# A change to a kernel

A Trainium2 kernel in Tile. Each change is traced through the code before it is run; then its result is given, and at the end why.

## The inputs

From the reference program:

~~~python
D_MODEL = 1024
BATCH = 1
SEQ = 512
DEPTH = 1
GRID_W = 64
CTX_LEN = 256
N_GROUPS = 4
GROUP_W = D_MODEL // N_GROUPS
GROUP_HEADS = 4
HEAD_DIM = GROUP_W // GROUP_HEADS
NA_WIN_H = 8
NA_WIN_W = 16
DN_CONV_K = 5
DN_CHUNK = 64
DIFF_DIM = HEAD_DIM // 2
Q_BLOCK = 128
FT_DIM = GROUP_W // GROUP_HEADS
N_EXPERTS = 16
EC_FACTOR = 2
D_EXPERT = 2 * D_MODEL
ROPE_BASE = 10000.0
RMS_EPS = 1e-6
IN_WIDTHS = (GROUP_W, GROUP_W, GROUP_W, 3 * GROUP_W, 2 * GROUP_HEADS, 2 * GROUP_HEADS, GROUP_W, GROUP_W, GROUP_W, GROUP_W, GROUP_W)
IN_W = 11 * GROUP_W + 4 * GROUP_HEADS
F32 = jnp.float32
kernel_name = 'hybrid_parallel_group_dit_block'
_drawn_inputs = setup_inputs
def setup_inputs(seed: int = 0) -> dict:
    key = jax.random.key(seed)
    ks = jax.random.split(key, 24)
    nrm = lambda k, shape, s: jax.random.normal(k, shape, F32) * s
    H = GROUP_HEADS
    a_init = jax.random.uniform(ks[9], (DEPTH, 2, H), F32, 1.0, 16.0)
    dt_init = jnp.exp(jax.random.uniform(ks[10], (DEPTH, 2, H), F32, math.log(1e-3), math.log(1e-1)))
    return {
        'x': nrm(ks[0], (BATCH, SEQ, D_MODEL), 1.0),
        'c': nrm(ks[1], (BATCH, D_MODEL), 1.0),
        'ctx': nrm(ks[2], (BATCH, CTX_LEN, D_MODEL), 1.0),
        'c_ctx': nrm(ks[3], (D_MODEL,), 1.0),
        'w_mod': nrm(ks[4], (DEPTH, D_MODEL, 6 * D_MODEL), 0.5 * D_MODEL ** -0.5),
        'b_mod': nrm(ks[5], (DEPTH, 6 * D_MODEL), 0.01),
        'norm1_g': 1.0 + nrm(ks[6], (DEPTH, D_MODEL), 0.02),
        'w_in': nrm(ks[7], (DEPTH, D_MODEL, IN_W), D_MODEL ** -0.5),
        'na_rpb': nrm(ks[8], (DEPTH, H, 2 * NA_WIN_H - 1, 2 * NA_WIN_W - 1), 0.02),
        'dn_conv_w': nrm(ks[11], (DEPTH, DN_CONV_K, 3 * GROUP_W), DN_CONV_K ** -0.5),
        'dn_a_log': jnp.log(a_init),
        'dn_dt_bias': dt_init + jnp.log(-jnp.expm1(-dt_init)),
        'dn_norm_g': 1.0 + nrm(ks[12], (DEPTH, HEAD_DIM), 0.02),
        'df_lambda': nrm(ks[13], (DEPTH, 4, DIFF_DIM), 0.1),
        'df_norm_g': 1.0 + nrm(ks[14], (DEPTH, HEAD_DIM), 0.02),
        'ft_w': nrm(ks[15], (DEPTH, GROUP_W, GROUP_W), GROUP_W ** -0.5),
        'w_out': nrm(ks[16], (DEPTH, D_MODEL, D_MODEL), D_MODEL ** -0.5),
        'norm2_g': 1.0 + nrm(ks[17], (DEPTH, D_MODEL), 0.02),
        'w_router': nrm(ks[18], (DEPTH, D_MODEL, N_EXPERTS), D_MODEL ** -0.5),
        'w_gate': nrm(ks[19], (DEPTH, N_EXPERTS, D_MODEL, D_EXPERT), D_MODEL ** -0.5),
        'w_up': nrm(ks[20], (DEPTH, N_EXPERTS, D_MODEL, D_EXPERT), D_MODEL ** -0.5),
        'w_down': nrm(ks[21], (DEPTH, N_EXPERTS, D_EXPERT, D_MODEL), D_EXPERT ** -0.5),
        'final_norm_g': 1.0 + nrm(ks[22], (D_MODEL,), 0.02),
    }
def setup_inputs(seed=0):
    import zlib
    import numpy as np
    out = dict(_drawn_inputs(seed))
    spreads = {}
    factors = {'b_mod': 5.43,
     'norm1_g': 8.0,
     'na_rpb': 135.398,
     'dn_a_log': 2.995,
     'dn_norm_g': 8.0,
     'df_lambda': 4.35,
     'df_norm_g': 59.219,
     'norm2_g': 8.0,
     'final_norm_g': 23.624}
    for name, (base, spread) in spreads.items():
        noise = np.random.default_rng([zlib.crc32(name.encode()), seed]).standard_normal(out[name].shape)
        drawn = base * np.exp(spread * noise) if base else spread * noise
        out[name] = jnp.asarray(drawn.astype(out[name].dtype))
    for name, factor in factors.items():
        out[name] = (out[name] * factor).astype(out[name].dtype)
    return out
~~~

## The kernel

This version passes the check below. Parts that the changes do not touch are left out, as marked.

~~~python
import itertools
import numpy as np
import concourse.bass as bass
from concourse import mybir
F32 = mybir.dt.float32
I32 = mybir.dt.int32
F32R = mybir.dt.float32r
AF = mybir.ActivationFunctionType
ALU = mybir.AluOpType
AX = mybir.AxisListType
PSUM = bass.MemoryType.PSUM
D = 1024
S = 512
L = 256
T = S + L
NT = T // 128
NE = 16
CAP = 64
FE = 2048
H = 4
DH = 64
GW = 64
EPS = 1e-6
LAM_INIT = 0.8 - 0.6 * 1.0
NEG = -1.0e30
PA, RA, RB = 2, 9, 9
FNA, FDF = (1, 1), (1, 1)
def bc(ap, shape):
    return ap.to_broadcast(shape)
def build(tc, I, out, dbg=None, stop=None):
    nc = tc.nc
    V, A, G, SY = nc.vector, nc.scalar, nc.gpsimd, nc.sync
    pinned = [False]
    class PE:
        @staticmethod
        def matmul(*args, **kw):
            r = nc.tensor.matmul(*args, **kw)
            return tc.keep_in_program_order(r) if pinned[0] else r
        @staticmethod
        def transpose(*args, **kw):
            r = nc.tensor.transpose(*args, **kw)
            return tc.keep_in_program_order(r) if pinned[0] else r
    dbg = dbg or {}
    uid = [0]
    def tl(pool, shape, tag, dt=F32):
        uid[0] += 1
        return pool.tile(shape, dt, name=f"{tag}_{uid[0]}", tag=tag)
    def dump(name, ap, sl=slice(None)):
        if name in dbg:
            SY.dma_start(dbg[name][sl], ap)
    def rsqrt(pool, src, scale, eps, key=""):
        shp = list(src.shape)
        one = shp[1:] == [1]
        t = tl(pool, shp, "rs_t" + key)
        V.tensor_scalar(t, src, scale, eps, op0=ALU.mult, op1=ALU.add)
        yi = tl(pool, shp, "rs_i" + key, I32)
        V.tensor_scalar(yi, t.bitcast(I32), 1, None, op0=ALU.logical_shift_right)
        yj = tl(pool, shp, "rs_j" + key, I32)
        V.tensor_scalar(yj, yi, -1.0, float(0x5F3759DF), op0=ALU.mult, op1=ALU.add)
        V.tensor_scalar(t, t, -0.5, None, op0=ALU.mult)
# ... lines 61 to 73 left out
    with contextlib.ExitStack() as es:
        en = es.enter_context
        const = en(tc.tile_pool(name="const", bufs=1))
        ps = en(tc.tile_pool(name="ps", bufs=1, space=PSUM))
        def pa():
            uid[0] += 1
            return ps.tile([128, 512], F32, name=f"pa_{uid[0]}", tag="pa", bufs=PA)
        def pd():
            uid[0] += 1
            return ps.tile([128, 512], F32, name=f"pd_{uid[0]}", tag="pd")
        def pe():
            uid[0] += 1
            return ps.tile([128, 512], F32, name=f"pe_{uid[0]}", tag="pe")
        alt = itertools.cycle((pd, pe))
        def pde():
            return next(alt)()
        def pb():
            uid[0] += 1
            return ps.tile([128, 1024], F32, name=f"pb_{uid[0]}", tag="pb", bufs=2)
        def load(pool, name, shape, q=None):
            t = tl(pool, shape, name)
            (q or SY).dma_start(t, I[name])
            return t
        def rhalf(c):
            return slice(c * 64, c * 64 + 64)
        sm = en(tc.tile_pool(name="sm", bufs=1))
        mp = en(tc.tile_pool(name="mp", bufs=1))
        hp = en(tc.tile_pool(name="hp", bufs=1))
        w4p = en(tc.tile_pool(name="w4p", bufs=2))
        dr = en(tc.tile_pool(name="dr", bufs=1, space=bass.MemoryType.DRAM))
        rp1_es = en(contextlib.ExitStack())
        con2 = rp1_es.enter_context(tc.tile_pool(name="con2", bufs=1))
        cc = load(con2, "cc", [128, 8, 2])
        ident = load(const, "ident", [128, 128])
        sel = load(const, "sel", [128, 2])
        selb = load(const, "selb", [128, 128])
# ... lines 110 to 118 left out
        def stg(shape, nm, dt=F32):
            uid[0] += 1
            return mp.tile(shape, dt, name=f"{nm}_{uid[0]}", tag="mx", bufs=4)
        def w4(which, shape, nm, dt=F32):
            uid[0] += 1
            return w4p.tile(shape, dt, name=f"{nm}_{uid[0]}", tag=f"w{which}")
        hx_es = en(contextlib.ExitStack())
        hx = hx_es.enter_context(tc.tile_pool(name="hx", bufs=2, side="right"))
        def x12(shape, nm, dt=F32):
            uid[0] += 1
            return hx.tile(shape, dt, name=f"{nm}_{uid[0]}", tag="hx")
        hh6 = hp.tile([128, 6, T], F32R, name="hh6", tag="H")
        hh2 = con2.tile([128, 2, T], F32R, name="hh2", tag="hh2")
        hh = lambda k: hh6[:, k] if k < 6 else hh2[:, k - 6]
        hl2 = [x12([128, 4, T], "hl", F32R) for _ in range(2)]
        hl = lambda k: hl2[k // 4][:, k % 4]
        def mod_block(*args):
            for mm in mod_steps(*args):
                pass
            return mm
        def mod_steps(cb, wfn, msalloc, ps_, m2=None, m5=None):
            pm = ps_()
            for kk in range(2):
                if kk:
                    yield mm.ins
                for g2_ in range(2):
                    w = wfn(cb, kk, g2_)
                    for gi in range(2):
                        g = 2 * g2_ + gi
                        mm = PE.matmul(pm[32 * g:32 * g + 32], lhsT=sp[:, kk * 4 + g, :], rhs=w[:, gi * 512:(gi + 1) * 512],
                                  start=kk == 0, stop=kk == 1, tile_position=(0, 32 * g))
            ms = msalloc([128, 512], "ms")
            A.activation(ms, pm, AF.Copy)
            yield mm.ins
            cols = slice(cb * 512, (cb + 1) * 512)
            if cb in (4, 5):
# ... lines 155 to 159 left out
            elif cb in (10, 11):
# ... lines 161 to 163 left out
                PE.matmul(pr[hs], lhsT=selb[:, hs], rhs=ms, start=True, stop=False)
                PE.matmul(pr[hs], lhsT=ident[hs, hs], rhs=m5[hs], start=False, stop=True)
                A.activation(m5[hs], pr[hs], AF.Copy)
            else:
# ... lines 168 to 170 left out
                V.tensor_tensor(mcol[:, cb * 4:cb * 4 + 4, :], pc[:, 0:8].rearrange("p (a b) -> p a b", b=2),
                                bc(bcol[:, cb * 4:cb * 4 + 4].unsqueeze(2), [128, 4, 2]), op=ALU.add)
            yield mm.ins
        LAT, CTX = slice(L, T), slice(0, L)
        def win_raw(g, m, kh):
            raw = w4("A", [128, 4, 128] if kh is not None else [128, 8, 128], "wr")
            SY.dma_start(raw, I["win"][2 * g + m] if kh is None else I["win"][2 * g + m][:, 4 * kh:4 * kh + 4])
            return raw
        def win_parts(raw):
            wh = w4("B", list(raw.shape), "wh", F32R)
            wl = w4("C", list(raw.shape), "wl", F32R)
            A.activation(wh, raw, AF.Copy)
            G.tensor_tensor(wl, raw, wh.bitcast(F32), op=ALU.subtract)
            return wh, wl
        def win(g, m, kh=None):
            return win_parts(win_raw(g, m, kh))
        def proj_ct(w, ts, p, kh=None):
            wh, wl = w
            k0 = 4 * kh if kh else 0
            for k in range(k0, 8 if kh != 0 else 4):
                PE.matmul(p, lhsT=wh[:, k - k0], rhs=hh(k)[:, ts], start=k == 0, stop=False)
                PE.matmul(p, lhsT=wh[:, k - k0], rhs=hl(k)[:, ts], start=False, stop=False)
                PE.matmul(p, lhsT=wl[:, k - k0], rhs=hh(k)[:, ts], start=False, stop=k == 7)
            return p
        with tc.tile_pool(name="st", bufs=1) as st:
# ... lines 196 to 202 left out
            for i in range(6):
                junk = w4("A", [128, D], "junk")
                A.activation(junk, xa_[:, i], AF.Square, accum_out=ssq[:, i:i + 1])
            r1 = [rsqrt(st, ssq[:, i:i + 3], 1.0 / D, EPS, f"x{i}") for i in (0, 3)]
            def x_tile(i):
                r = r1[i // 3][:, i % 3:i % 3 + 1]
                if i % 2:
                    G.tensor_scalar(xa_[:, i], xa_[:, i], r, 0.0, op0=ALU.mult, op1=ALU.add)
                else:
                    V.tensor_scalar(xa_[:, i], xa_[:, i], r, None, op0=ALU.mult)
                pt = pb()
                for k in range(8):
                    PE.transpose(pt[:, k * 128:(k + 1) * 128], xa_[:, i, k * 128:(k + 1) * 128], ident)
                ptv = pt.rearrange("p (a b) -> p a b", b=128)
                V.tensor_copy(hT[:, 0:4, i * 128:(i + 1) * 128], ptv[:, 0:4])
                A.activation(hT[:, 4:8, i * 128:(i + 1) * 128], ptv[:, 4:8], AF.Copy)
            wmt = {}
            def wm_load(cb):
                for kk in range(2):
                    uid[0] += 1
                    wmt[cb, kk] = st.tile([128, 2048], F32, name=f"wm_{uid[0]}", tag="wm", bufs=6)
                    SY.dma_start(wmt[cb, kk], I["wmod"][cb, kk])
            def wraw(b):
                raw = stg([128, 4, 128], "wraw")
                SY.dma_start(raw, I["win"][6 + b][:, 0:4])
                return raw
# ... lines 229 to 236 left out
            def mod(cb):
                return mod_block(cb, lambda cb, kk, g: wmt[cb, kk][:, g * 1024:(g + 1) * 1024], lambda sh, nm: tl(st, sh, nm), pde)
            def modulate(q):
                kq = slice(4 * q, 4 * q + 4)
                V.scalar_tensor_tensor(a1[:, kq], mcol[:, 8 + 4 * q:12 + 4 * q, :], 1.0, bc(g1[:, kq].unsqueeze(2), [128, 4, 2]), op0=ALU.add, op1=ALU.mult)
                for k in range(4 * q, 4 * q + 4):
                    for ts, c in ((LAT, 0), (CTX, 1)):
                        A.activation(hh(k)[:, ts], hT[:, k, ts], AF.Identity, bias=mcol[:, k, c:c + 1], scale=a1[:, k, c:c + 1])
                    V.tensor_scalar(hT[:, k, L:T], hT[:, k, L:T], a1[:, k, 0:1], mcol[:, k, 0:1], op0=ALU.mult, op1=ALU.add)
                    V.tensor_scalar(hT[:, k, 0:L], hT[:, k, 0:L], a1[:, k, 1:2], mcol[:, k, 1:2], op0=ALU.mult, op1=ALU.add)
                    (G if k % 2 else V).tensor_tensor(hl(k), hT[:, k], hh(k).bitcast(F32), op=ALU.subtract)
            def first_half(b):
                w = win_parts(raws[b])
                p = pa() if b < 2 else pb()
                half.append((p[:, 0:512], p[:, 512:768] if b >= 2 else None))
                proj_ct(w, LAT, half[b][0], 0)
                if b >= 2:
                    proj_ct(w, CTX, half[b][1], 0)
# ... lines 255 to 270 left out
        rp1 = rp1_es.enter_context(tc.tile_pool(name="rp1", bufs=1))
        rp_es = en(contextlib.ExitStack())
        rp = rp_es.enter_context(tc.tile_pool(name="rp", bufs=1))
        def w3(shape, nm, tag="X"):
            uid[0] += 1
            return rp.tile(shape, F32, name=f"{nm}_{uid[0]}", tag=tag, bufs=2)
        def bd(shape, nm, dt=F32):
            uid[0] += 1
            return rp.tile(shape, dt, name=f"{nm}_{uid[0]}", tag="bd", bufs=3)
        def slot8(i, shape, nm):
            uid[0] += 1
            return rp.tile(shape, F32, name=f"{nm}_{uid[0]}", tag=f"b{i}", bufs=1)
        cs = tl(rp1, [128, 6, 772], "C")
        convw = load(con2, "convw", [128, 6, 5])
        NX = 776
# ... lines 286 to 304 left out
        def tcol(p):
            return p * 128 if p < 2 else 260 + (p - 2) * 128
# ... lines 307 to 359 left out
        V.tensor_scalar(den, ex, 2.0, None, op0=ALU.add)
        V.reciprocal(den, den)
        V.tensor_tensor(z, ex, den, op=ALU.mult)
        V.tensor_tensor(z2, z, z, op=ALU.mult)
# ... lines 364 to 367 left out
        V.tensor_tensor(pol, pol, z, op=ALU.mult)
        V.tensor_scalar(xa, xa, 0.0, None, op0=ALU.max)
        V.scalar_tensor_tensor(pol, pol, 2.0, xa, op0=ALU.mult, op1=ALU.add)
# ... lines 371 to 376 left out
        V.tensor_scalar(bx, bx, 1.0, None, op0=ALU.add)
        be = tl(con2, [128, 2, 6, 4], "be")
# ... lines 379 to 396 left out
        A2 = rp1.tile([128, 4, 2, 8, 64], F32, name="A2", tag="C")
        LT = tl(rp1, [128, 2, 6, 4, 64], "LT")
        for p in range(6):
# ... lines 400 to 417 left out
            E = gm
# ... lines 419 to 450 left out
        TB = slot8(6, [128, 1536], "TB")
# ... lines 452 to 481 left out
        def inverse(n):
            pp = ((0, 1), (1, 0), (2, 5), (3, 4), (4, 3), (5, 2))[n]
            A1 = rp1.tile([128, 2, 8, 64], F32, name=f"A1_{n}", tag="A1", bufs=2)
            A1t[n] = A1
            TV = TVt[:, n % 2]
            R, K = Rb[0], Kb[n % 2]
# ... lines 488 to 506 left out
            X = V0
            for it in range(3):
# ... lines 509 to 512 left out
                X = w3([128, 8, 64], "X")
# ... lines 514 to 539 left out
        def chunk_of(s):
            return [s, 3 - s if s < 4 else 15 - s]
        def prep_x(s):
            X = w3([128, 2, 4, 64], "XS", "XS")
            Xt[s] = X
            for d, n in enumerate(chunk_of(s)):
                hs = rhalf(n % 2)
                A.activation(X[hs, d], vN[hs, n // 2].rearrange("p (h e) -> p h e", h=4), AF.Copy)
            return X
        def step(s):
# ... lines 550 to 552 left out
            if s == 0:
                X = prep_x(0)
                V.memset(X[64:128, 0], 0.0)
                V.memset(X[0:64, 1], 0.0)
            X = Xt.pop(s)
# ... lines 558 to 592 left out
        oacc = tl(rp1, [128, 4, 256], "oacc")
# ... lines 594 to 611 left out
        def block(g, m, use, ctx=False):
            w = win(g, m)
            pl = proj_ct(w, LAT, pa())
            pc = proj_ct(w, CTX, pa()[:, 0:L]) if ctx else None
            nxt = use(m, pl, pc)
            for f in later:
                f()
            later[:] = [nxt] if nxt else []
        def use_gate(m, pl, pc):
            A.activation(gate[:, m], pl, AF.Silu)
        def use_u(m, pl, pc):
            st_ = stg([128, S], "ust")
            A.activation(st_, pl, AF.Copy)
            SY.dma_start(uT_d[m], st_)
        def use_naq(m, pl, pc):
            hi, lo = stg([128, S], "nqh", F32R), stg([128, S], "nql", F32R)
            hv, lv = (t.rearrange("p (n r c) -> p n r c", n=4, c=16) for t in (hi, lo))
            pv = pl.rearrange("p (r n c) -> p n r c", n=4, c=16)
            A.activation(hv, pv, AF.Copy)
            V.tensor_tensor(lv, pv, hv.bitcast(F32), op=ALU.subtract)
            for x, t in enumerate((hi, lo)):
                SY.dma_start(naq_d[m, rhalf(x)].rearrange("d h t -> h d t"), t.bitcast(F32))
        def use_nak(m, pl, pc):
            hi, lo = stg([128, T], "nkh", F32R), stg([128, T], "nkl", F32R)
            for sl, p in ((LAT, pl), (CTX, pc)):
                A.activation(hi[:, sl], p, AF.Copy, scale=0.125)
                V.scalar_tensor_tensor(lo[:, sl], p, 0.125, hi[:, sl].bitcast(F32), op0=ALU.mult, op1=ALU.subtract)
            for x, t in enumerate((hi, lo)):
                for j in range(2):
                    SY.dma_start(nak_d[m, rhalf(j), x].rearrange("d h t -> h d t"), t.bitcast(F32))
        def use_nav(m, pl, pc):
# ... lines 643 to 653 left out
            def post():
                pc = pa()
                for i in range(2):
                    PE.transpose(pc[:, i * 128:(i + 1) * 128], vcT[:, i * 128:(i + 1) * 128], ident)
                vc = stg([128, 2, 128], "nvc")
                V.tensor_copy(vc, pc[:, 0:256].rearrange("p (i c) -> p i c", i=2))
                SY.dma_start(nav_d[m, :, 8:10], vc)
                vs = stg([128, 8, 128], "nvs")
                for w2 in range(2):
                    pt = pa()
                    for j in range(4):
                        wi, hf = 2 * w2 + j // 2, j % 2
                        PE.transpose(pt[:, j * 128:(j + 1) * 128], nvT[:, wi, hf * 128:(hf + 1) * 128], ident)
                    A.activation(vs[:, 4 * w2:4 * w2 + 4, :], pt.rearrange("p (a b) -> p a b", b=128), AF.Copy)
                SY.dma_start(nav_d[m, :, 0:8], vs)
            return post
        def use_df(which):
            def use(m, pl, pc):
# ... lines 672 to 680 left out
                def post():
                    pr = pa()
                    PE.matmul(pr, lhsT=rot, rhs=lat, start=True, stop=True)
                    V.tensor_tensor(si, pr, si, op=ALU.mult)
# ... lines 685 to 696 left out
        def use_dfv(m, pl, pc):
# ... lines 698 to 700 left out
            def post():
                vs = stg([128, 6, 128], "dvs")
                for i0, i1 in ((0, 2), (2, 6)):
                    p = pa()
                    for i in range(i0, i1):
                        PE.transpose(p[:, (i - i0) * 128:(i - i0 + 1) * 128], vT[:, i * 128:(i + 1) * 128], ident)
                    A.activation(vs[:, i0:i1, :], p.rearrange("p (a b) -> p a b", b=128)[:, 0:i1 - i0], AF.Copy)
                for h in range(2):
                    SY.dma_start(df_d[2 * m + h, :, 2560:2944].rearrange("p (i c) -> p i c", c=64), vs[:, :, h * 64:h * 64 + 64])
# ... lines 710 to 726 left out
        def head_norm(src, blocks, dst, gain, ps_, gt=None):
            cols = slice(blocks[0] * 128, (blocks[-1] + 1) * 128)
            nh = 2 * len(blocks)
            s1 = tl(con2, [128, 4 * nh], f"hn_s{nh}")
            hv = lambda t: t.rearrange("p (h e) -> p h e", e=64)
            for i in range(4):
                sq = w3([128, 64 * nh], "hsq")
                G.tensor_tensor(sq, src[:, i, cols], src[:, i, cols], op=ALU.mult)
                V.tensor_reduce(s1[:, nh * i:nh * i + nh], hv(sq), axis=AX.X, op=ALU.add)
            r = rsqrt(con2, s1, 1.0 / DH, EPS, f"h{nh}")
            for i in range(4):
                V.tensor_tensor(hv(src[:, i, cols]), hv(src[:, i, cols]), bc(r[:, nh * i:nh * i + nh].unsqueeze(2), [128, nh, 64]), op=ALU.mult)
            for b in blocks:
                pt = ps_()
                for i in range(4):
                    PE.transpose(pt[:, i * 128:(i + 1) * 128], src[:, i, b * 128:(b + 1) * 128], ident)
                if gt is None:
                    V.tensor_scalar(dst[:, b], pt, gain, None, op0=ALU.mult)
# ... lines 745 to 748 left out
        F1 = rp1.tile([128, 3072], F32, name="F1", tag="LT")
        up = slot8(5, [128, 4, 512], "up")
        M = rp1.tile([128, 2, 512], F32, name="M", tag="oacc")
        F4 = rp1.tile([128, 1024], F32, name="F4", tag="qn")
# ... lines 753 to 758 left out
        def fourier():
            for b in range(2):
                p = pe()
                for cs_i in range(2):
                    PE.matmul(p[:, cs_i * 256:(cs_i + 1) * 256], lhsT=dftd[:, cs_i, :], rhs=ftw[:, b, :], start=True, stop=True)
                A.activation(M[:, b, :], p, AF.Copy)
                yield
            for i in range(4):
                p = pe()
                for b in range(2):
                    PE.matmul(p, lhsT=uT[:, b, i * 128:(i + 1) * 128], rhs=M[:, b, :], start=b == 0, stop=b == 1)
                A.activation(up[:, i, :], p, AF.Copy)
                yield
            for b in range(2):
                p = pe()
                for c in range(2):
                    cols = slice(0, 257) if c == 0 else slice(257, 512)
# ... lines 776 to 789 left out
        OFF = (0, -8, -16)
        rpb = slot8(6, [128, 4, 8, 48], "rpb")
        SY.dma_start(rpb, I["rpb"])
        shared = {}
        def load_na(b):
            nav = rp.tile([128, 10, 128], F32, name=f"nav{b}", tag=("kn", "vN")[b])
            X2 = x12([128, 2, 2, T], "X2", F32R)
            QS = w4("B", [128, 2, S], "QS", F32R)
            SY.dma_start(QS.bitcast(F32), naq_d[b])
            SY.dma_start(X2.bitcast(F32), nak_d[b])
            SY.dma_start(nav, nav_d[b])
            shared["na", b] = nav, X2, QS
        class NA:
            def __init__(self, b, qb):
                self.b, self.qb = b, qb
            def scores(self):
                b, qb = self.b, self.qb
                nav, X2, QS = shared["na", b]
                ty = (0, 1, 1, 2)[qb]
                c0 = 16 + OFF[ty]
                if qb != 2:
                    bi = w3([128, 512], "bi", "XS")
                    G.tensor_tensor(bi.rearrange("p (r c) -> p r c", c=32), rpb[:, 2 * b:2 * b + 2, :, c0:c0 + 32].rearrange("p h r c -> p (h r) c"),
                                    bc(nmask[:, ty:ty + 1, :], [128, 16, 32]), op=ALU.add)
                    shared["bi"] = bi
                bi = shared["bi"]
                s2 = pb()
                for g in range(2):
                    q_ = QS[:, g, qb * 128:(qb + 1) * 128]
                    for x in range(2):
                        ka = X2[:, x, g, LAT].rearrange("p (r c) -> p r c", c=GW)[:, :, KC0[qb]:KC0[qb] + 32]
                        PE.matmul(s2[:, g * 512:g * 512 + 256], lhsT=q_, rhs=ka, start=x == 0, stop=x == 1)
                    for x in range(2):
                        PE.matmul(s2[:, g * 512 + 256:g * 512 + 512], lhsT=q_, rhs=X2[:, x, g, CTX], start=x == 0, stop=x == 1)
                if qb == 3:
                    load_x(b)
                self.sb = w4("A", [128, 2, 512], "sb")
                for g in range(2):
                    sw, sc = s2[:, g * 512:g * 512 + 256], s2[:, g * 512 + 256:g * 512 + 512]
                    sb = self.sb[:, g]
                    mm = rp.tile([128, 8], F32, name=f"mm{b}{g}{qb}", tag="mm", bufs=8)
                    V.tensor_tensor_reduce(sb[:, 0:256], sw, bi[:, g * 256:g * 256 + 256], 1.0, -3.0e38, ALU.add, ALU.max, mm[:, 0:1])
                    V.tensor_reduce(mm[:, 1:2], sc, axis=AX.X, op=ALU.max)
                    V.tensor_scalar(mm[:, 2:3], mm[:, 0:1], mm[:, 1:2], -1.0, op0=ALU.max, op1=ALU.mult)
                    A.activation(sb[:, 256:512], sc, AF.Exp, bias=mm[:, 2:3], accum_out=mm[:, 3:4])
                    A.activation(sb[:, 0:256], sb[:, 0:256], AF.Exp, bias=mm[:, 2:3], accum_out=mm[:, 4:5])
                    V.tensor_tensor(mm[:, 5:6], mm[:, 3:4], mm[:, 4:5], op=ALU.add)
                    V.reciprocal(mm[:, 6:7], mm[:, 5:6])
                    G.tensor_scalar(sb, sb, mm[:, 6:7], 0.0, op0=ALU.mult, op1=ALU.add)
            def transposes(self):
                self.pT = w4("C", [128, 2, 4, 128], "pT")
                for g in range(2):
                    pt = pa()
                    for j in range(4):
                        PE.transpose(pt[:, j * 128:(j + 1) * 128], self.sb[:, g, j * 128:(j + 1) * 128], ident)
                    with tc.high_priority():
                        A.activation(self.pT[:, g], pt.rearrange("p (a b) -> p a b", b=128), AF.Copy)
            def values(self):
                b, qb = self.b, self.qb
                nav = shared["na", b][0]
                if qb == 0:
                    shared["po"] = pd()
                po = shared["po"]
                pov = po.rearrange("p (n t) -> p n t", n=4)
                for g in range(2):
                    for j in range(4):
                        vv = nav[:, 2 * qb + j if j < 2 else 6 + j]
                        PE.matmul(pov[rhalf(g), qb], lhsT=vv[:, g * 64:g * 64 + 64], rhs=self.pT[:, g, j, :], start=j == 0, stop=j == 3)
                if qb == 3:
                    V.tensor_copy(mix[0][:, b].rearrange("p (r n c) -> p n r c", n=4, c=16), po.rearrange("p (n r c) -> p n r c", n=4, c=16))
        lamv = tl(con2, [128, 4, 32], "lamv")
        SY.dma_start(lamv.rearrange("p a b -> p (a b)"), I["dflam"].partition_broadcast(128))
        lam = tl(con2, [128, 8], "lam")
        lj = tl(con2, [128, 32], "lj")
        for q in range(2):
            V.tensor_tensor_reduce(lj, lamv[:, 2 * q], lamv[:, 2 * q + 1], 1.0, 0.0, ALU.mult, ALU.add, lam[:, q:q + 1])
        A.activation(lam[:, 2:4], lam[:, 0:2], AF.Exp)
        V.tensor_scalar(lam[:, 4:5], lam[:, 2:3], lam[:, 3:4], LAM_INIT, op0=ALU.subtract, op1=ALU.add)
        V.tensor_scalar(lam[:, 5:6], lam[:, 4:5], -1.0, None, op0=ALU.mult)
        odf = slot8(5, [128, 4, 256], "odf")
        gd8 = tl(con2, [128, 1], "gd8")
        V.tensor_scalar(gd8, gdf, 1.0 - LAM_INIT, None, op0=ALU.mult)
        def load_x(h):
            Xh = x12([128, 2944], "Xh", F32R)
            SY.dma_start(Xh.bitcast(F32), df_d[h])
            shared["df", h] = Xh, rp.tile([128, 8], F32, name=f"rs{h}", tag="rs", bufs=4)
        class DF:
            def __init__(self, h, qb):
                self.h, self.qb = h, qb
            def scores(self):
                h, qb = self.h, self.qb
                Xh, rs = shared["df", h]
                QS = Xh[:, 0:1024].rearrange("p (m t) -> p m t", m=2)
                KS = Xh[:, 1024:2560].rearrange("p (m t) -> p m t", m=2)
                s2 = [pb(), pb()]
                for m in range(2):
                    for c0, c1 in ((0, 512), (512, 768)):
                        PE.matmul(s2[m][:, c0:c1], lhsT=QS[:, m, qb * 128:(qb + 1) * 128], rhs=KS[:, m, c0:c1], start=True, stop=True)
                mx_ = rp.tile([128, 8], F32, name=f"dmx{h}{qb}", tag="mm", bufs=8)
                pp = [w4("AB"[m], [128, T], f"dp{m}") for m in range(2)]
                for m in range(2):
                    V.tensor_reduce(mx_[:, m:m + 1], s2[m][:, 0:T], axis=AX.X, op=ALU.max, negate=True)
                    A.activation(pp[m], s2[m][:, 0:T], AF.Exp, bias=mx_[:, m:m + 1], accum_out=mx_[:, 2 + m:3 + m])
                V.reciprocal(mx_[:, 4:5], mx_[:, 3:4])
                V.tensor_scalar(mx_[:, 5:6], mx_[:, 4:5], mx_[:, 2:3], lam[:, 5:6], op0=ALU.mult, op1=ALU.mult)
                V.scalar_tensor_tensor(pp[0], pp[1], mx_[:, 5:6], pp[0], op0=ALU.mult, op1=ALU.add)
                V.reciprocal(rs[:, qb:qb + 1], mx_[:, 2:3])
                self.p = pp[0]
            def transposes(self):
                self.aT = w4("C", [128, 6, 128], "daT")
                for j0, j1 in ((0, 4), (4, 6)):
                    pt = pa()
                    for j in range(j0, j1):
                        PE.transpose(pt[:, (j - j0) * 128:(j - j0 + 1) * 128], self.p[:, j * 128:(j + 1) * 128], ident)
                    with tc.high_priority():
                        A.activation(self.aT[:, j0:j1, :], pt.rearrange("p (a b) -> p a b", b=128)[:, 0:j1 - j0], AF.Copy)
            def values(self):
                h, qb = self.h, self.qb
                Xh, rs = shared["df", h]
                dv = Xh[:, 2560:2944].bitcast(F32).rearrange("p (i c) -> p i c", i=6)
                if qb == 0:
                    shared["po"] = pd()
                po = shared["po"]
                pov = po.rearrange("p (n t) -> p n t", n=4)
                for j in range(6):
                    PE.matmul(pov[rhalf(j % 2), qb], lhsT=dv[:, j, :], rhs=self.aT[:, j, :], start=j < 2, stop=j >= 4)
                if qb < 3:
                    return
                oT = w3([128, S], "oT")
                A.activation(oT, po, AF.Copy)
                def back():
                    pt = pe()
                    for i in range(4):
                        PE.matmul(pt[:, i * 64:(i + 1) * 64], lhsT=oT[:, i * 128:(i + 1) * 128], rhs=id64, start=True, stop=True)
                    oh = odf[:, :, h * 64:(h + 1) * 64]
                    V.tensor_tensor(oh, pt[:, 0:256].rearrange("p (i c) -> p i c", i=4), bc(rs[:, 0:4].unsqueeze(2), [128, 4, 64]), op=ALU.mult)
                    sq = w3([128, 4, 64], "hsq")
                    s1 = tl(con2, [128, 4], "hn_s4")
                    G.tensor_tensor(sq, oh, oh, op=ALU.mult)
                    V.tensor_reduce(s1, sq, axis=AX.X, op=ALU.add)
                    r = rsqrt(con2, s1, 1.0 / DH, EPS, "h4")
                    V.tensor_tensor(oh, oh, bc(r.unsqueeze(2), [128, 4, 64]), op=ALU.mult)
                if h < 2:
                    load_x(h + 2)
                return back
        def mix_df(b):
            pt = pa()
            for i in range(4):
                PE.transpose(pt[:, i * 128:(i + 1) * 128], odf[:, i, b * 128:(b + 1) * 128], ident)
            V.tensor_scalar(mix[2][:, b], pt, gd8[:, 0:1], None, op0=ALU.mult)
        XL = hp.tile([128, 4608], F32, name="XL", tag="H")
        xl = XL[:, 0:4096].rearrange("p (i d) -> p i d", i=4)
        m5 = XL[:, 4096:4608]
        m2 = rp1.tile([128, 1024], F32, name="m2", tag="gate")
        KO = (6, 7, 2, 3, 0, 1, 4, 5)
# ... lines 945 to 948 left out
        def wm(cb, kk, g):
            if cb == 4:
                if not kk and not g:
                    wmt[4] = rp1.tile([128, 4, 1024], F32, name="wm4", tag="C")
                w = wmt[4][:, 2 * kk + g]
            else:
                tag = next(wtags)
                w = bd([128, 1024], "wm") if tag == "bd" else rp1.tile([128, 1024], F32, name=f"wm{cb}{kk}{g}", tag=tag)
            SY.dma_start(w, I["wmod"][cb, kk, :, g * 1024:(g + 1) * 1024])
            return w
        def wout(k):
            SY.dma_start(wo[k], I["wout"][k * 128:(k + 1) * 128])
        def wout_scale(k):
            for ns in (slice(0, 512), slice(512, 1024)):
                G.tensor_tensor(wo[k][:, ns], wo[k][:, ns], m2[:, ns], op=ALU.mult)
        def out_steps(i, nh, ks, tile):
            p = tile()
            for n, k in enumerate(ks):
                PE.matmul(p, lhsT=mix[k // 2][:, k % 2, i * 128:(i + 1) * 128], rhs=wo[k][:, nh * 512:(nh + 1) * 512],
                          start=n == 0, stop=n == len(ks) - 1)
                parts[i, nh].remove(k)
                if n < len(ks) - 1:
                    yield True
            ns = slice(nh * 512, nh * 512 + 512)
            V.tensor_tensor(xl[:, i, ns], xl[:, i, ns], p, op=ALU.add)
            yield False
        def filler():
            yield from fourier()
            msa = lambda cb: lambda sh, nm: rp1.tile(sh, F32, name=f"{nm}{cb}", tag="A1", bufs=2)
            ko = iter(KO)
            for cb in (4, 5, 8, 9, 6, 7):
                for mm in mod_steps(cb, wm, msa(cb), pe, m2):
                    if cb not in (4, 5):
                        k = next(ko, None)
                        if k is not None:
                            wout(k)
                            wout_scale(k)
                    yield mm
                if cb == 5:
                    WC = rp1.tile([128, 4, 1024], F32, name="WC", tag="C")
                    WL = rp1.tile([128, 3, 1024], F32, name="WL", tag="LT")
                    wo.update({k: WC[:, n] if n < 4 else WL[:, n - 4] for n, k in enumerate(KO[:7])})
                    wo[5] = rp1.tile([128, 1024], F32, name="WA", tag="A1", bufs=2)
            for i in range(4):
                SY.dma_start(xl[:, i], I["x"][i * 128:(i + 1) * 128])
        stream = filler()
        def fill(n):
            for _ in range(n):
                next(stream, None)
        units = [NA(b, qb) for b in range(2) for qb in range(4)] + [DF(h, qb) for h in range(4) for qb in range(4)]
        load_na(0)
        load_na(1)
        late = {}
        pinned[0] = True
        units[0].scores()
        units[1].scores()
        for n in range(len(units) + 1):
            fa, fb = FNA if n < 8 else FDF
            if n < len(units):
                units[n].transposes()
            fill(fa)
            if n:
                back = units[n - 1].values()
                if back:
                    late[n + 1] = back
                    if units[n - 1].h % 2:
                        late[n + 3] = lambda b=units[n - 1].h // 2: mix_df(b)
            if n + 2 < len(units):
                units[n + 2].scores()
            fill(fb)
            late.pop(n, lambda: None)()
        print("left", sum(1 for _ in stream))
        for n in sorted(late):
            late[n]()
        pinned[0] = False
        dump("m2", m2)
        for n in range(4):
            dump("mixT", mix[n], (slice(None), slice(2 * n, 2 * n + 2)))
        V.scalar_tensor_tensor(a2, mcol[:, 32:40, 0], 1.0, g2, op0=ALU.add, op1=ALU.mult)
        wr = load(con2, "wr", [128, 8, NE])
        trit = load(sm, "trit", [128, 2, 128])
        RT = w4("A", [128, 1024], "RT")
        wk = RT[0:16, 0:512]
        wrs = RT[:, 512:640].rearrange("p (k e) -> p k e", e=NE)
        V.tensor_tensor(wrs, wr, bc(mcol[:, 24:32, 0:1], [128, 8, NE]), op=ALU.mult)
        brow = RT[:, 640:656]
        V.tensor_reduce(brow, wrs.rearrange("p k e -> p e k"), axis=AX.X, op=ALU.add)
        pr = pe()
        PE.matmul(pr[:, 0:NE], lhsT=trit[:, 1, :], rhs=brow, start=True, stop=True)
        lgb = RT[:, 656:672]
        V.tensor_copy(lgb, pr[:, 0:NE])
        V.tensor_tensor(wrs, wr, bc(a2.unsqueeze(2), [128, 8, NE]), op=ALU.mult)
        rp_es.close()
        hx_es.close()
        ringa = en(tc.tile_pool(name="ringa", bufs=RA, side="right"))
        ringb = None
        wcount = itertools.count()
        def wchunk(src):
            w = tl(ringa if next(wcount) % (RA + RB) < RA else ringb, [128, 2048], "w")
            SY.dma_start(w if len(src.shape) == 2 else w.rearrange("p (k d) -> p k d", d=src.shape[-1]), src)
            return w
        m5w = {(cb, kk): wchunk(I["wmod"][cb, kk]) for cb in (10, 11) for kk in range(2)}
# ... lines 1051 to 1054 left out
        def out_proj(i):
            for nh in range(2):
                for _ in out_steps(i, nh, list(parts[i, nh]), pa):
                    pass
            junk = w4("B", [128, D], "jk")
            s2 = tl(sm, [128, 1], f"s2{i}")
            A.activation(junk, xl[:, i], AF.Square, accum_out=s2)
            r2.append(rsqrt(sm, s2, 1.0 / D, EPS, f"{i}"))
        def router(i):
            pt = pb()
            for k in range(8):
                PE.transpose(pt[:, k * 128:(k + 1) * 128], xl[:, i, k * 128:(k + 1) * 128], ident)
            xT = w4("C", [128, 8, 128], "xT")
            ptv = pt.rearrange("p (k t) -> p k t", k=8)
            A.activation(xT[:, 0:4], ptv[:, 0:4], AF.Copy)
# ... lines 1070 to 1074 left out
            V.scalar_tensor_tensor(aff[:, i], lg[:, 0:16], r2[i][:, 0:1], lgb, op0=ALU.mult, op1=ALU.add)
            V.tensor_reduce(mxl[:, 0:1], aff[:, i], axis=AX.X, op=ALU.max, negate=True)
            A.activation(aff[:, i], aff[:, i], AF.Exp, bias=mxl[:, 0:1], accum_out=mxl[:, 1:2])
            V.reciprocal(mxl[:, 2:3], mxl[:, 1:2])
            V.tensor_scalar(aff[:, i], aff[:, i], mxl[:, 2:3], None, op0=ALU.mult)
            pt = pe()
            PE.transpose(pt[0:16, 0:128], aff[:, i, :], ident)
            V.tensor_copy(wk[:, i * 128:(i + 1) * 128], pt[0:16, 0:128])
        for i in range(5):
# ... lines 1084 to 1093 left out
        ringb = en(tc.tile_pool(name="ringb", bufs=RB))
        m8 = tl(sm, [16, 8], "m8")
        for cb in (10, 11):
            mod_block(cb, lambda cb, kk, g: m5w[cb, kk][:, g * 1024:(g + 1) * 1024], lambda sh, nm: w4("C", sh, nm),
                      pe, None, m5)
        dump("m5", m5)
        for r in range(8):
            V.max(m8, wk)
            V.match_replace(wk, m8, wk, -1.0)
        pw = pd()
        for i in range(4):
            PE.transpose(pw[:, i * 16:(i + 1) * 16], wk[:, i * 128:(i + 1) * 128], ident[0:16, 0:16])
        mk = tl(sm, sh, "mk")
        V.tensor_scalar(mk, pw[:, 0:64].rearrange("p (i e) -> p i e", e=16), 0.0, None, op0=ALU.is_lt)
# ... lines 1108 to 1112 left out
        slot = tl(sm, sh, "slot")
# ... lines 1114 to 1118 left out
        for ee in range(last + 1):
            shp = [128, 4, CAP]
            OX = w4("A", [128, 768], "OX")
            OH = OX[:, 0:256].rearrange("p (i c) -> p i c", c=CAP)
            V.tensor_tensor(OH, bc(iota.unsqueeze(1), shp), bc(slot[:, :, ee:ee + 1], shp), op=ALU.is_equal)
            xg = OX[:, 256:768].rearrange("p (k c) -> p k c", c=CAP)
            px = pa()
            for i in range(4):
                for q in range(2):
                    PE.matmul(px[rhalf(q)], lhsT=OH[:, i], rhs=xn2[i][:, q * 512:(q + 1) * 512], start=i == 0, stop=i == 3)
            xgn = w4("C", [128, 512], "xgn")
            A.activation(xgn, px, AF.Copy)
            px = pa()
            for j in range(4):
                PE.transpose(px[:, j * 128:(j + 1) * 128], xgn[:, j * 128:(j + 1) * 128], ident)
            pxv = px.rearrange("p (j q c) -> p q j c", q=2, c=CAP)
            xgv = xg.rearrange("p (q j) c -> p q j c", q=2)
# ... lines 1136 to 1138 left out
            for k in range(8):
# ... lines 1140 to 1142 left out
                for pd_, w in ((pgt, wg_), (pup, wu_)):
                    for n in range(2):
                        for q in range(2):
                            PE.matmul(pd_[rhalf(q), n * 512:(n + 1) * 512], lhsT=xg[:, k, :],
                                      rhs=w[:, q * 1024 + n * 512:q * 1024 + (n + 1) * 512], start=k == 0, stop=k == 7)
            hid = w4("B", [128, 1024], "hid")
            for n in range(2):
                ns = slice(n * 512, n * 512 + 512)
                A.activation(hid[:, ns], pgt[:, ns], AF.Silu)
                V.tensor_tensor(hid[:, ns], hid[:, ns], pup[:, ns], op=ALU.mult)
            hT2 = w4("C", [128, 1024], "hT2")
            hv2 = hT2.rearrange("p (j q c) -> p j q c", q=2, c=CAP)
            for n in range(2):
                pt = pa()
                for j in range(4):
                    PE.transpose(pt[:, j * 128:(j + 1) * 128], hid[:, (4 * n + j) * 128:(4 * n + j + 1) * 128], ident)
                A.activation(hT2[:, n * 512:(n + 1) * 512], pt, AF.Copy)
            V.tensor_tensor(OH, OH, bc(aff[:, :, ee:ee + 1], shp), op=ALU.mult)
            po = pa()
            for i in range(4):
                for q in range(2):
                    PE.matmul(po[rhalf(q), i * 128:(i + 1) * 128], lhsT=OH[:, i, :], rhs=ident, start=True, stop=True)
            OY = w4("B", [128, 1024], "OY")
            OT, y = OY[:, 0:512], OY[:, 512:1024]
            A.activation(OT, po, AF.Copy)
            if ee < last:
                py = pa()
                for c in range(8):
                    w = wchunk(I["wdown"][ee, c * 256:(c + 1) * 256, :].rearrange("(k p) d -> p k d", p=128))
# ... lines 1172 to 1185 left out
                continue
            gfin = w4("A", [128, D], "gfin")
            SY.dma_start(gfin, I["gfin"].partition_broadcast(128))
            s3 = tl(sm, [128, 4, 4], "s3")
            xo = [stg([128, D], "xo") for _ in range(4)]
            for n, (c0, c1) in enumerate(((0, 512), (512, 768), (768, 1024))):
                wd, hs, cols, yc = c1 - c0, rhalf(c0 // 512), slice(c0, c1), slice(c0 % 512, c0 % 512 + c1 - c0)
                kb = 2048 // wd
                py = pa()
                for c in range(16 // kb):
                    w = wchunk(I["wdown"][ee, c * kb * 128:(c + 1) * kb * 128, cols].rearrange("(k p) d -> p k d", p=128))
# ... lines 1197 to 1227 left out
    same = (i[:, None] // 64) == (i[None, :] // 64)
# ... lines 1229 to 1257 left out
    sc = 32.0 ** -0.5
# ... lines 1259 to 1274 left out
def layout(x, c, ctx, c_ctx, w_mod, b_mod, norm1_g, w_in, na_rpb, dn_conv_w, dn_a_log, dn_dt_bias, dn_norm_g,
           df_lambda, df_norm_g, ft_w, w_out, norm2_g, w_router, w_gate, w_up, w_down, final_norm_g):
    A = np.ascontiguousarray
    I = constants()
# ... lines 1279 to 1293 left out
    rp = np.zeros((128, 4, 8, 48), wi.dtype)
# ... lines 1295 to 1302 left out
    I["gdn"] = A(np.tile(dn_norm_g[0], 2).reshape(128, 1))
    I["gdf"] = A(np.tile(df_norm_g[0], 2).reshape(128, 1))
# ... lines 1305 to 1311 left out
def kernel(**inputs):
# ... lines 1313 to 1318 left out
    for name, a in layout(**{k: np.asarray(v) for k, v in inputs.items()}).items():
        arrays[f"in_{name}"] = a
        aps[name] = nc.dram_tensor(f"in_{name}", a.shape, _mybir.dt.from_np(a.dtype), kind="ExternalInput").ap()
    out = nc.dram_tensor("out_0", (S, D), _mybir.dt.float32, kind="ExternalOutput").ap()
# ... lines 1323 to 1327 left out
~~~

## The check

Each version is built for the chip and then run in the instruction-level simulator with its race detector on. The run must end, and the outputs must be finite and agree with the reference within bounds. A version can fail by a data race, a semaphore race, a deadlock, NaN or inf, wrong values, a read of memory that it has not written, or a refusal by the build. The simulator fills memory that was never written with NaN and refuses most reads of bytes that still belong to an earlier tile. Tile gives a tile its slot at its first write; tiles of one tag take their slots in the order in which the code first writes them, while other ready work may be reordered; a deadlock over slots is found when the kernel is built.

## Change 1, to the kernel above

~~~diff
--- before.py
+++ after.py
@@ -29,17 +29,18 @@
     return ap.to_broadcast(shape)
 def build(tc, I, out, dbg=None, stop=None):
     nc = tc.nc
-    V, A, G, SY = nc.vector, nc.scalar, nc.gpsimd, nc.sync
+    G, SY = nc.gpsimd, nc.sync
     pinned = [False]
-    class PE:
-        @staticmethod
-        def matmul(*args, **kw):
-            r = nc.tensor.matmul(*args, **kw)
-            return tc.keep_in_program_order(r) if pinned[0] else r
-        @staticmethod
-        def transpose(*args, **kw):
-            r = nc.tensor.transpose(*args, **kw)
-            return tc.keep_in_program_order(r) if pinned[0] else r
+    class Pinned:
+        def __init__(self, engine):
+            self.engine = engine
+        def __getattr__(self, name):
+            f = getattr(self.engine, name)
+            def op(*args, **kw):
+                r = f(*args, **kw)
+                return tc.keep_in_program_order(r) if pinned[0] else r
+            return op
+    PE, V, A = (Pinned(e) for e in (nc.tensor, nc.vector, nc.scalar))
     dbg = dbg or {}
     uid = [0]
     def tl(pool, shape, tag, dt=F32):
@@ -823,27 +824,32 @@
                         PE.matmul(s2[:, g * 512 + 256:g * 512 + 512], lhsT=q_, rhs=X2[:, x, g, CTX], start=x == 0, stop=x == 1)
                 if qb == 3:
                     load_x(b)
+                self.s2, self.bi = s2, bi
+            def maxima(self):
                 self.sb = w4("A", [128, 2, 512], "sb")
+                self.mm = mm = rp.tile([128, 2, 8], F32, name=f"mm{self.b}{self.qb}", tag="mm", bufs=4)
+                s4 = self.s2.rearrange("p (g x c) -> p g x c", g=2, x=2)
                 for g in range(2):
-                    sw, sc = s2[:, g * 512:g * 512 + 256], s2[:, g * 512 + 256:g * 512 + 512]
-                    sb = self.sb[:, g]
-                    mm = rp.tile([128, 8], F32, name=f"mm{b}{g}{qb}", tag="mm", bufs=8)
-                    V.tensor_tensor_reduce(sb[:, 0:256], sw, bi[:, g * 256:g * 256 + 256], 1.0, -3.0e38, ALU.add, ALU.max, mm[:, 0:1])
-                    V.tensor_reduce(mm[:, 1:2], sc, axis=AX.X, op=ALU.max)
-                    V.tensor_scalar(mm[:, 2:3], mm[:, 0:1], mm[:, 1:2], -1.0, op0=ALU.max, op1=ALU.mult)
-                    A.activation(sb[:, 256:512], sc, AF.Exp, bias=mm[:, 2:3], accum_out=mm[:, 3:4])
-                    A.activation(sb[:, 0:256], sb[:, 0:256], AF.Exp, bias=mm[:, 2:3], accum_out=mm[:, 4:5])
-                    V.tensor_tensor(mm[:, 5:6], mm[:, 3:4], mm[:, 4:5], op=ALU.add)
-                    V.reciprocal(mm[:, 6:7], mm[:, 5:6])
-                    G.tensor_scalar(sb, sb, mm[:, 6:7], 0.0, op0=ALU.mult, op1=ALU.add)
+                    V.tensor_tensor_reduce(self.sb[:, g, 0:256], s4[:, g, 0], self.bi[:, g * 256:g * 256 + 256], 1.0, -3.0e38, ALU.add, ALU.max, mm[:, g, 0:1])
+                V.tensor_reduce(mm[:, :, 1:2], s4[:, :, 1], axis=AX.X, op=ALU.max)
+                V.tensor_tensor(mm[:, :, 2:3], mm[:, :, 0:1], mm[:, :, 1:2], op=ALU.max)
+                V.tensor_scalar(mm[:, :, 2:3], mm[:, :, 2:3], -1.0, None, op0=ALU.mult)
+                for g in range(2):
+                    A.activation(self.sb[:, g, 256:512], s4[:, g, 1], AF.Exp, bias=mm[:, g, 2:3], accum_out=mm[:, g, 3:4])
+                    A.activation(self.sb[:, g, 0:256], self.sb[:, g, 0:256], AF.Exp, bias=mm[:, g, 2:3], accum_out=mm[:, g, 4:5])
+            def weights(self):
+                mm = self.mm
+                V.tensor_tensor(mm[:, :, 5:6], mm[:, :, 3:4], mm[:, :, 4:5], op=ALU.add)
+                V.reciprocal(mm[:, :, 6:7], mm[:, :, 5:6])
+                for g in range(2):
+                    V.tensor_scalar(self.sb[:, g], self.sb[:, g], mm[:, g, 6:7], None, op0=ALU.mult)
             def transposes(self):
                 self.pT = w4("C", [128, 2, 4, 128], "pT")
                 for g in range(2):
                     pt = pa()
                     for j in range(4):
                         PE.transpose(pt[:, j * 128:(j + 1) * 128], self.sb[:, g, j * 128:(j + 1) * 128], ident)
-                    with tc.high_priority():
-                        A.activation(self.pT[:, g], pt.rearrange("p (a b) -> p a b", b=128), AF.Copy)
+                    A.activation(self.pT[:, g], pt.rearrange("p (a b) -> p a b", b=128), AF.Copy)
             def values(self):
                 b, qb = self.b, self.qb
                 nav = shared["na", b][0]
@@ -885,24 +891,26 @@
                 for m in range(2):
                     for c0, c1 in ((0, 512), (512, 768)):
                         PE.matmul(s2[m][:, c0:c1], lhsT=QS[:, m, qb * 128:(qb + 1) * 128], rhs=KS[:, m, c0:c1], start=True, stop=True)
-                mx_ = rp.tile([128, 8], F32, name=f"dmx{h}{qb}", tag="mm", bufs=8)
-                pp = [w4("AB"[m], [128, T], f"dp{m}") for m in range(2)]
+                self.s2 = s2
+            def maxima(self):
+                self.mx = mx_ = rp.tile([128, 2, 8], F32, name=f"dmx{self.h}{self.qb}", tag="mm", bufs=4)[:, 0]
+                self.p = [w4("AB"[m], [128, T], f"dp{m}") for m in range(2)]
                 for m in range(2):
-                    V.tensor_reduce(mx_[:, m:m + 1], s2[m][:, 0:T], axis=AX.X, op=ALU.max, negate=True)
-                    A.activation(pp[m], s2[m][:, 0:T], AF.Exp, bias=mx_[:, m:m + 1], accum_out=mx_[:, 2 + m:3 + m])
+                    V.tensor_reduce(mx_[:, m:m + 1], self.s2[m][:, 0:T], axis=AX.X, op=ALU.max, negate=True)
+                    A.activation(self.p[m], self.s2[m][:, 0:T], AF.Exp, bias=mx_[:, m:m + 1], accum_out=mx_[:, 2 + m:3 + m])
+            def weights(self):
+                mx_, rs = self.mx, shared["df", self.h][1]
                 V.reciprocal(mx_[:, 4:5], mx_[:, 3:4])
                 V.tensor_scalar(mx_[:, 5:6], mx_[:, 4:5], mx_[:, 2:3], lam[:, 5:6], op0=ALU.mult, op1=ALU.mult)
-                V.scalar_tensor_tensor(pp[0], pp[1], mx_[:, 5:6], pp[0], op0=ALU.mult, op1=ALU.add)
-                V.reciprocal(rs[:, qb:qb + 1], mx_[:, 2:3])
-                self.p = pp[0]
+                V.scalar_tensor_tensor(self.p[0], self.p[1], mx_[:, 5:6], self.p[0], op0=ALU.mult, op1=ALU.add)
+                V.reciprocal(rs[:, self.qb:self.qb + 1], mx_[:, 2:3])
             def transposes(self):
                 self.aT = w4("C", [128, 6, 128], "daT")
                 for j0, j1 in ((0, 4), (4, 6)):
                     pt = pa()
                     for j in range(j0, j1):
-                        PE.transpose(pt[:, (j - j0) * 128:(j - j0 + 1) * 128], self.p[:, j * 128:(j + 1) * 128], ident)
-                    with tc.high_priority():
-                        A.activation(self.aT[:, j0:j1, :], pt.rearrange("p (a b) -> p a b", b=128)[:, 0:j1 - j0], AF.Copy)
+                        PE.transpose(pt[:, (j - j0) * 128:(j - j0 + 1) * 128], self.p[0][:, j * 128:(j + 1) * 128], ident)
+                    A.activation(self.aT[:, j0:j1, :], pt.rearrange("p (a b) -> p a b", b=128)[:, 0:j1 - j0], AF.Copy)
             def values(self):
                 h, qb = self.h, self.qb
                 Xh, rs = shared["df", h]
@@ -918,7 +926,7 @@
                 oT = w3([128, S], "oT")
                 A.activation(oT, po, AF.Copy)
                 def back():
-                    pt = pe()
+                    pt = pa()
                     for i in range(4):
                         PE.matmul(pt[:, i * 64:(i + 1) * 64], lhsT=oT[:, i * 128:(i + 1) * 128], rhs=id64, start=True, stop=True)
                     oh = odf[:, :, h * 64:(h + 1) * 64]
@@ -1000,23 +1008,31 @@
         load_na(1)
         late = {}
         pinned[0] = True
-        units[0].scores()
-        units[1].scores()
-        for n in range(len(units) + 1):
+        for n in range(2):
+            units[n].scores()
+            units[n].maxima()
+            if not n:
+                units[0].weights()
+        NU = len(units)
+        for n in range(NU + 1):
             fa, fb = FNA if n < 8 else FDF
-            if n < len(units):
+            if n < NU:
                 units[n].transposes()
+            if n + 2 < NU:
+                units[n + 2].scores()
+            if n + 1 < NU:
+                units[n + 1].weights()
             fill(fa)
+            if n + 2 < NU:
+                units[n + 2].maxima()
             if n:
                 back = units[n - 1].values()
                 if back:
                     late[n + 1] = back
                     if units[n - 1].h % 2:
                         late[n + 3] = lambda b=units[n - 1].h // 2: mix_df(b)
-            if n + 2 < len(units):
-                units[n + 2].scores()
+            late.pop(n, lambda: None)()
             fill(fb)
-            late.pop(n, lambda: None)()
         print("left", sum(1 for _ in stream))
         for n in sorted(late):
             late[n]()
~~~

### Trace

1. Hunks in order.
 - `PE` becomes one instance of a wrapper `Pinned`, and `V` and `A` become instances too. While `pinned[0]` is true, Vector and Scalar instructions also go through `tc.keep_in_program_order`. `G` and `SY` stay raw.
 - `NA.scores` is split into `scores`, `maxima`, `weights`. Tag `mm` goes from `[128, 8]`, bufs 8, to `[128, 2, 8]`, bufs 4. The per-g reduce, max and sum become joint over g. The scaling of `sb` moves from `G` to `V`. `high_priority` goes.
 - `DF.scores` is split the same way. `self.p` becomes a list.
 - `back` takes `pa()` instead of `pe()`.
 - The unit loop is reordered, and `late.pop` moves ahead of `fill(fb)`.

2. Wrapper. Does each name resolve? `self.engine` is an instance attribute set in `__init__`, so `__getattr__` is reached only for engine method names. Outside the pinned region `op` returns `r` itself, so `mm.ins` in `mod_steps` keeps its source. Inside, `mm` is the return of `keep_in_program_order`, as it was for `PE`. `(G if k % 2 else V).tensor_tensor` resolves through the wrapper. Whether `keep_in_program_order` takes Vector and Scalar instructions is not printed; nothing shown restricts it to TensorE.

3. Shapes in `NA.maxima`. `s4` views `[128, 1024]` as g=2, x=2, c=256. `s4[:, g, 0]` is columns g*512 to g*512+255, the old `sw`; `s4[:, g, 1]` is the old `sc`. `V.tensor_reduce(mm[:, :, 1:2], s4[:, :, 1], ...)` reduces `[128, 2, 256]` to two values per partition at elements 1 and 9. The input spans two banks; the Trainium skill, in its advanced details, says one instruction may read several PSUM banks. The output keeps a final size-1 dim, as `mm[:, 1:2]` did for a `[128, 256]` input.

4. Are the values the same? Column 2 is max(column 0, column 1), then times -1, equal to the old fused form. Columns 3 and 4 come from `accum_out` per g; 5 and 6 are their sum and reciprocal over both g. Every column read has a writer: 0 by `tensor_tensor_reduce`, 1 by the reduce, 2 by max, 3 and 4 by the Exps. Column 7 is never read. Legality: `V.tensor_tensor_reduce` has one PSUM input and SBUF `bi`; the new `tensor_tensor` instructions are SBUF only, all starting at partition 0, so the two-quadrant hazard does not arise. The `V.tensor_scalar` on `sb` is in place over identical bytes.

5. Could Vector and Scalar meet in one bank of `s2`? Scalar's first Exp needs `mm[:, 0, 2:3]`, which follows both `tensor_tensor_reduce` instructions and the joint reduce through data. All Vector reads of `s2` therefore precede Scalar's reads. The skill's PSUM page treats even read against read on one bank and quadrant as a collision, so this dependency matters; the data chain supplies it. In DF, `s2[0]` and `s2[1]` are separate `pb` tiles of two banks each, so Vector's reduce of m=1 beside Scalar's Exp of m=0 is in other banks.

6. Pinning three engines: does any first write need a slot whose old tile has a reader later in program order? Take `pb`, 2 slots. The prologue runs scores 0, maxima 0, weights 0, scores 1, maxima 1. Trip n=0 runs transposes 0, then scores 2, which takes the slot of unit 0, already read by maxima 0. At n=6, scores 8 is the first DF unit and takes both slots; maxima 7 was written in trip 5 and maxima 6 in trip 4. At n=21, scores 23 takes both slots after maxima 22 in trip 20. No later reader remains.

7. `w4` tags, 2 slots each. Tag A: maxima n+2 takes the slot of unit n, last read by transposes n at the head of the same trip. Tag B: the two `QS` tiles hold both slots. `QS` of b=0 is last read in scores 3 (trip 1), `QS` of b=1 in scores 7 (trip 5). The first `dp1` comes in maxima 8 (trip 6), and later ones take slots freed by weights n, written in trip n-1. Tag C: transposes n takes the slot of unit n-2, read by values n-2 in trip n-1. All backward.

8. `mm`, 4 slots, one tile per unit, live from maxima to weights: at most two live. Bytes are 4*64 against 8*32, unchanged. Does `bi` in tag `XS` outlive its slot now that it is read in `maxima`? Units 0 and 1 take slots 0 and 1, and unit 2 reuses `bi` of unit 1 through `shared["bi"]`. Unit 3 (trip 1) takes slot 0 after maxima 0. Unit 4 (trip 2) takes slot 1 after maxima 2 (trip 0). It closes.

9. `hx`: `load_x(0)` in scores 3 follows that unit's matmuls, the last readers of `X2` of b=0; likewise scores 7. `load_x(h + 2)` follows the values of qb=3. For h=0 that is trip 12; head 2's first unit is 16, scored in trip 14. Its `shared["df", 2]` entry exists before weights 16 in trip 15.

10. `pe` was shared by `back` and the filler, while `mod_steps` keeps `pm` open across yields: matmuls kk=0, yield, kk=1, copy. With `back` on `pa()`, the pinned loop leaves `pe` to the filler, whose second `ps_()` follows the copy of `pm`. Is `pa` free for `back`? Both transposes tiles of the trip are copied by `A` earlier in program order. `mix_df` likewise runs alone in its trip. `pd` changes hands at qb=0, after the copy at qb=3. Part of `mod_steps` and `fourier` is left out.

11. `late`. Head 0 finishes in trip 12, so `late[13]`; head 1 in trip 16, so `late[17]` and `late[19]`; head 2 gives 21; head 3 in trip 24 gives 25 and 27, run after the loop in sorted order. No key collides, and each `mix_df` follows both of its heads. In tag `X`, `oT` is read in `back` before `hsq` is written; two slots suffice. `rs` column qb=3 of head 0 is written by weights 11 in trip 10, before `back` in trip 13.

12. Filler tags. In `A1`, the order is ms4, ms5, ms8, ms9, ms6, `WA` (first written when k=5 is loaded at the second yield of cb 6), ms7. `WA` takes the slot of ms9 and ms7 that of ms6, each finished by then. `SY` and `G` are unpinned and feed the pinned stream; the waits traced on their tiles point backward.

13. DF order. `weights` reads `mx_` 2 and 3 from both Exps and updates `self.p[0]` in place; transposes reads `self.p[0]`, written in the previous trip. Unit 8 passes weights in trip 7 and transposes in trip 8.

14. Weighing. No certain fault was found. The main hazard is a slot cycle now that Vector and Scalar are pinned; the riskiest new access is the joint reduce over two banks of `s2`, with its slot reused by scores n+2. `units[n + 2].maxima()` in the trip before closes that. A residual risk lies in unseen filler lines and in the builder's pin on the new engines. The forecast is a pass.

Verdict before the run: it passes the check (chance of passing: 84 in 100).

### Result

The version passed the check.

## Why change 1 passed

A near version deadlocked:

~~~text
DeadlockException: Deadlock detected!
Tile pe_628_4071 (needed by I-4072, InstMatmult from kernel.py::40) is waiting for a slot of tag 'pe' of pool 'ps' (bufs=1); all of that tag's slots are held by pe_623_4045.
Tile wm711_4191 (needed by I-4192, InstDMACopy from kernel.py::965) is waiting for a slot of tag 'oacc' of pool 'rp1' (bufs=1); all of that tag's slots are held by wm610_4104.
Tile Xh_668_4256 (needed by I-4257, InstDMACopy from kernel.py::880) is waiting for a slot of tag 'hx' of pool 'hx' (bufs=2); all of that tag's slots are held by Xh_546_3615, Xh_616_4012.
If the tiles on a line above must be live at the same time, raise bufs= for their tag or give some of them another tag.
[cut]
~~~

From that version to this one:

~~~diff
--- before.py
+++ after.py
@@ -927,5 +927,5 @@
                 A.activation(oT, po, AF.Copy)
                 def back():
-                    pt = pe()
+                    pt = pa()
                     for i in range(4):
                         PE.matmul(pt[:, i * 64:(i + 1) * 64], lhsT=oT[:, i * 128:(i + 1) * 128], rhs=id64, start=True, stop=True)
~~~

`pe` has one slot (pool `ps`, `bufs=1`). `mod_steps` takes `pm = ps_()` from it, writes the `kk=0` matmuls, yields, and only on the next `fill` writes the `kk=1` matmuls and the copy `A.activation(ms, pm, AF.Copy)` that ends its use.

The change moves `late.pop(n, ...)` between the two fills, so `back` can land inside that open span. In the near version `back` takes `pe()`. Its pinned matmul (I-4072, waiting for `pe_628_4071`) needs the slot held by `pe_623_4045`, whose remaining matmuls are pinned behind it. The message names these two tiles, and the differing line is `pt = pe()`. Likely `pe_623` is cb 6's `pm`: `wm610_4104`, a `kk=1` weight of cb 6, still holds `oacc`. `Xh_668` is queued behind as well.

`pt = pa()` keeps it right: both transposes tiles of the trip have their copies earlier in program order, and the filler is then alone on `pe` during the unit loop. The deciding rule, one slot plus pinned order, comes from the code and the message.

Before the change, PE was pinned too and `back` used `pe()`, but it ran after `fill(fb)`, likely once `pm` had been copied; `fourier`'s yields are partly left out.

On a chip. No chip run of this version is shown, and a pass in the simulator leaves that open.

The trace in hindsight. Step 10 decided it: it saw `pm` open across yields and that `pa()` leaves `pe` to the filler. It did not show that the old slot would deadlock at the new place of `late.pop`, and step 14 ranked the two-bank reduce of `s2` as the riskiest access, while the near version broke on `pe`.

Two false steps. Step 10, "`mix_df` likewise runs alone in its trip". That holds for `late[19]`; `late[27]` runs after the loop, following `late[25]`. Step 14, "`units[n + 2].maxima()` in the trip before closes that": from unit 2 on, the joint reduce of unit n is written two trips before `scores` n+2, in trip n-2, as step 6 has it for unit 6; the order still closes.

The pass settles step 2's doubt, that `keep_in_program_order` takes Vector and Scalar instructions, and the doubt over the left-out parts of `mod_steps` and `fourier`, for the build and simulator.

To carry over. When calls are reordered around a generator that holds a one-slot PSUM tile open across a yield, check whether any pinned instruction placed inside that span needs the same tag; its wait for the slot then blocks the instructions that would free it.
